# A change to a kernel

A Trainium2 kernel in raw Bass. Each change is traced through the code before it is run; then its result is given, and at the end why.

## The inputs

From the reference program:

~~~python
D_MODEL = 1024
BATCH = 1
SEQ = 1024
DEPTH = 1
DEC_BATCH = 8
DEC_SEQ = 8
PAST_LEN = 4096
PAGE_SIZE = 128
ATTN_HEADS = 4
QK_DIM = 64
V_DIM = 2 * QK_DIM
ATTN_WIDTH = ATTN_HEADS * V_DIM
QK_COLS = ATTN_HEADS * 2 * QK_DIM
ROT_DIM = QK_DIM // 4
ROPE_THETA = 500000.0
Q_BLOCK = 128
RG_WIDTH = D_MODEL - ATTN_WIDTH
RG_BLOCKS = 8
RG_BLOCK_W = RG_WIDTH // RG_BLOCKS
RG_C = 8.0
CONV_WIDTH = 4
MIX_WIDTH = ATTN_WIDTH + RG_WIDTH
IN_WIDTH = 2 * QK_COLS + ATTN_WIDTH + 2 * RG_WIDTH
PEER_HEADS = 8
PEER_KEYS = 128
PEER_EXPERTS = PEER_KEYS * PEER_KEYS
PEER_TOPK = 16
PEER_QHALF = 128
PEER_BLOCK = 128
PLE_DIM = 256
LN_EPS = 1e-5
DEEPNORM_ALPHA = (2.0 * DEPTH) ** 0.25
DEEPNORM_BETA = (8.0 * DEPTH) ** -0.25
kernel_name = 'hybrid_diffattn_rglru_peer_step'
~~~

The reference program's inputs, by name, type and shape:

~~~text
x_prompt: float32 [1, 1024, 1024]
x_sample: float32 [8, 8, 1024]
p_prompt: float32 [1, 1, 1024, 256]
p_sample: float32 [1, 8, 8, 256]
cache_k: float32 [1, 320, 128, 4, 128]
cache_v: float32 [1, 320, 128, 4, 128]
state_h: float32 [1, 8, 512]
state_conv: float32 [1, 8, 3, 512]
page_table: int32 [8, 32]
w_in: float32 [1, 1024, 2560]
lambda_q1: float32 [1, 64]
lambda_k1: float32 [1, 64]
lambda_q2: float32 [1, 64]
lambda_k2: float32 [1, 64]
subln_g: float32 [1, 128]
conv_w: float32 [1, 4, 512]
conv_b: float32 [1, 512]
rg_wa: float32 [1, 8, 64, 64]
rg_ba: float32 [1, 512]
rg_wx: float32 [1, 8, 64, 64]
rg_bx: float32 [1, 512]
rg_lambda: float32 [1, 512]
w_out: float32 [1, 1024, 1024]
ln1_g: float32 [1, 1024]
ln1_b: float32 [1, 1024]
peer_wq: float32 [1, 1024, 2048]
peer_keys: float32 [1, 8, 2, 128, 128]
peer_u: float32 [1, 16384, 1024]
peer_v: float32 [1, 16384, 1024]
ln2_g: float32 [1, 1024]
ln2_b: float32 [1, 1024]
ple_w: float32 [1, 256, 1024]
ple_gate_w: float32 [1, 1024, 1024]
ple_gate_b: float32 [1, 1024]
~~~

## The kernel

This version passes the check below. Parts that the changes do not touch are left out, as marked.

~~~python
import math
from collections import namedtuple
from contextlib import ExitStack
import concourse.bass as bass
from concourse import mybir
F32 = mybir.dt.float32
I32 = mybir.dt.int32
U32 = mybir.dt.uint32
ALU = mybir.AluOpType
BF16 = mybir.dt.bfloat16
ACT = mybir.ActivationFunctionType
AX_X = mybir.AxisListType.X
P = 128
D = 1024
KC = D // P
SEQ = 1024
NT = SEQ // P
DB, DS = 8, 8
SR = DB * DS
PAST, PAGE = 4096, 128
NPG = PAST // PAGE
H, QK, VD = 4, 64, 128
AW = H * VD
RW = D - AW
RC = RW // P
# ... lines 26 to 29 left out
PH, PK, TOPK = 8, 128, 16
NGT = 4
NDT = NT - NGT
NR = 3
# ... lines 34 to 44 left out
        self.eng, self.sem, self.n = eng, sem, 0
    def add(self, ins):
        ins.then_inc(self.sem, 1)
        self.n += 1
# ... lines 49 to 54 left out
def rows(dram, start, n):
    return dram[bass.ds(start, n), :]
def head_of(a, h):
    return a["peer_wq"].rearrange("(k p) n -> p k n", p=P)[:, :, 2 * PK * h:2 * PK * (h + 1)]
def program(nc, a, o):
    top = ExitStack()
    def maker(ctx):
        def sb(name, shape, dt=F32):
            return ctx.enter_context(nc.sbuf_tensor(name, shape, dt))
        def ps(name, shape=(P, 512)):
            return ctx.enter_context(nc.psum_tensor(name, list(shape), F32))
        sems = []
        def sem(name):
            sems.append(nc.alloc_semaphore(name=name))
            return sems[-1]
        def give_back():
            if sems:
                nc.clear_and_free_semaphores(sems)
                nc.all_engine_barrier()
        ctx.callback(give_back)
        return sb, ps, sem
    with top:
        sb, _, sem = maker(top)
        ident = sb("ident", [P, P])
        nlam = sb("nlam", [P, 1])
        g_row = sb("g_row", [P, VD])
        smask = sb("smask", [P, DS])
        cbase = sb("cbase", [P, H * DS])
        hmask = sb("hmask", [P, H])
        sel = sb("sel", [P, H * DS])
        qTs = sb("qTs", [P, H, SR])
        kTs = sb("kTs", [P, H, SR])
        mixS = sb("mixS", [P, KC, SR])
        x1_d = nc.dram_tensor("x1_scratch", (SEQ + SR, D), F32, kind="Internal").ap()
        ffn_d = nc.dram_tensor("ffn_scratch", (NGT * P, D), F32, kind="Internal").ap()
# ... lines 90 to 95 stand in the diff
        s_wq = [sem(f"s_wq{n}") for n in range(NR)]
        room = wq[:].rearrange("p k n -> p (k n)")
        kT, qT, v_all, spare = [room[:, n * 4 * D:(n + 1) * 4 * D] for n in range(4)]
        x1Td = kT.rearrange("p (k t) -> p k t", k=KC)
# ... lines 100 to 102 left out
        with ExitStack() as c1:
            sb1, _, _ = maker(c1)
# ... lines 105 to 109 left out
            mixR = sb1("mixR", [P, RC, SEQ])
            with ExitStack() as c2:
                sb2, _, sem2 = maker(c2)
# ... lines 113 to 116 left out
                def load_w_in(sp):
                    sp.dma_start(xrow, rows(a["x_prompt"], 0, P)).then_inc(s_x, 16)
# ... lines 119 to 129 left out
                constants(nc, a, maker, ident, nlam, g_row, causal, smask, cbase, hmask, sel, rgp, hba, sp4, rope,
                          load_w_in)
                projection(nc, a, o, maker, ident, rgp, hba, sp4, rope, qTs, kTs, mixS, mixR, kT, qT, v_all,
                           w_in, s_w, xrow, s_x, spare, load_w_rest)
            mixA = sb1("mixA", [P, H, SEQ])
            sb1, _, sem1 = maker(c1)
            w_out, g1, b1 = sb1("w_out", [P, KC, D]), sb1("g1", [P, D]), sb1("b1", [P, D])
            s_wo = sem1("s_wo")
            zeros = sb1("zeros", [P, 2 * D])
            def load_w_out(sp):
                wv = a["w_out"].rearrange("(k p) n -> p k n", p=P)
                for k in range(KC):
                    sp.dma_start(w_out[:, k, :], wv[:, k, :]).then_inc(s_wo, 16)
                sp.dma_start(g1[:], a["ln1_g"].to_broadcast([P, D])).then_inc(s_wo, 16)
                sp.dma_start(b1[:], a["ln1_b"].to_broadcast([P, D])).then_inc(s_wo, 16)
            def load_wq(sp):
# ... lines 146 to 153 stand in the diff
        lq = sb("lq", [P, 4, QK])
        raw = sb("raw", [8 * RC, P])
# ... lines 156 to 158 left out
        bank = ps("c_bank")
        bank2 = ps("c_bank2")
# ... lines 161 to 167 left out
        with nc.Block() as block:
            @block.sync
            def _(sp):
                for n, name in enumerate(("lambda_q1", "lambda_k1", "lambda_q2", "lambda_k2")):
                    sp.dma_start(lq[:, n, :], a[name].to_broadcast([P, QK])).then_inc(s_ld, 16)
                sp.dma_start(g_row[:], a["subln_g"].to_broadcast([P, VD])).then_inc(s_ld, 16)
# ... lines 174 to 183 left out
            def _(pool):
                pool.memset(ident[:], 0.0).then_inc(s_pool, 1)
# ... lines 186 to 195 left out
            def _(pe):
                pe.wait_ge(s_pool, 5)
                pe.wait_ge(s_ld, 160)
                pe.transpose(bank[:, 0:8 * RC], raw[:], ident[0:8 * RC, 0:8 * RC]).then_inc(s_pe, 1)
                pe.transpose(bank2[:, 0:DS], smT[:], ident[0:DS, 0:DS]).then_inc(s_pe, 1)
# ... lines 201 to 258 left out
def projection(nc, a, o, maker, ident, rgp, hba, sp4, rope, qTs, kTs, mixS, mixR, kT, qT, v_all,
               w_in, s_w, xrow, s_x, spare, ahead):
    with ExitStack() as ctx:
        sb, ps, sem = maker(ctx)
# ... lines 263 to 284 left out
        B = [ps(f"p_bank{n}") for n in range(8)]
        s_rg = sem("s_rg")
        s_zero = sem("s_zero")
        s_st = sem("s_st")
# ... lines 289 to 296 left out
        with nc.Block() as block:
            @block.sync
            def _(sp):
# ... lines 300 to 305 left out
                sp.dma_start(tail[:, 0, :], a["state_conv"]).then_inc(s_st, 16)
                sp.dma_start(tail[0:DB, 1, :], a["state_h"]).then_inc(s_st, 16)
                def out_tile(t, R, kd, vd, v_src, at):
                    sp.wait_ge(s["rope"], t + 1)
                    sp.dma_start(rows(kd, at, R), qk[0:R, AW:2 * AW]).then_inc(s["kout"], 16)
                    sp.wait_ge(s["vev"], t + 1)
                    sp.dma_start(rows(vd, at, R), v_src).then_inc(s["vout"], 16)
# ... lines 313 to 432 left out
            def _(act):
# ... lines 434 to 438 left out
                def rg_tail(t, R, L, dec_t):
                    G = R // L
# ... lines 441 to 506 left out
            def _(dve):
# ... lines 508 to 513 left out
                def rg_tail(t, R, L, dec_t, inp_t, hb_t, y_dst):
                    G = R // L
# ... lines 516 to 543 left out
                def conv(t, R, L, xr_t, carry):
                    G = R // L
# ... lines 546 to 615 left out
                rg_tail(NT, SR, DS, decs, inps, hbs,
                        lambda c: mixS[:, RC + c, :].rearrange("p (g l) -> p g l", g=DB))
                dve.wait_ge(s["hT"], 2)
                for c in range(RC):
                    ch.add(dve.tensor_copy(cst[:, c, :].rearrange("p (g j) -> p g j", g=DB),
# ... lines 621 to 627 stand in the diff
        qz = sb("qz", [P, NQ, 2, P])
        pm = [spare[:, n * 2 * SEQ:(n + 1) * 2 * SEQ].rearrange("p (m t) -> p m t", m=2) for n in range(2)]
# ... lines 630 to 635 left out
        nb = sb("nb", [P, NT, 2])
        z = sb("z", [P, NT, 2])
        rz = sb("rz", [P, NT, 2])
        ss = sb("ss", [P, 3, H * NT])
        res = [sb(f"res{n}", [P, D]) for n in range(2)]
        S = [ps(f"a_s{m}", (P, 2 * 512)) for m in range(2)]
        TB = [ps(f"a_t{n}") for n in range(2)]
        OB = [ps(f"a_o{n}") for n in range(2)]
        B = [[S[n][:, 512 * h:512 * h + 512] for h in range(2)] for n in range(2)]
        XB = OB
        ln = LayerNorm(sb, sem, "ln1", g1, b1)
        s_res = [sem(f"s_m_res{n}") for n in range(2)]
        s_st = [sem(f"s_m_st{n}") for n in range(2)]
        sx = {n: sem("s_m_" + n) for n in ("mm", "sum", "x1", "ch", "xt", "xe")}
        TILES = list(range(NGT, NT)) + list(range(NGT))
# ... lines 651 to 657 left out
        def wait(eng, sm, value):
            if not isinstance(value, int) or value > 0:
                eng.wait_ge(sm, value)
# ... lines 661 to 668 left out
        with nc.Block() as block:
            @block.sync
            def _(sp):
                def load(g):
                    sp.dma_start(res[g % 2][:], rows(a["x_prompt"], TILES[g] * P, P)).then_inc(s_res[g % 2], 16)
                ahead(sp)
                sp.wait_ge(s["zero"], 2)
                for g in gate_d:
                    flat = g.rearrange("(p e) t -> p (e t)", p=P)
                    for n in range(0, PK * P, 2 * D):
# ... lines 679 to 691 stand in the diff
            def _(pool):
                def take(hd, i):
# ... lines 694 to 713 left out
            def _(pe):
                def scores(hd, i):
                    G = hd * NT + i
# ... lines 717 to 760 left out
                def x1_turn(g):
                    pe.wait_ge(sx["x1"], g + 1)
                    wait(pe, sx["xe"], 2 * g)
                    for h in range(2):
# ... lines 765 to 767 left out
                        last.then_inc(sx["xt"], 1)
                walk(pe, steps)
                pe.wait_ge(s_wo, 16 * (KC + 2))
# ... lines 771 to 773 left out
                for g in range(4):
                    heads_turn(g)
                    if g % 2:
                        half_mix(1, g // 2, mixR, H)
                for g in range(NT):
                    wait(pe, sx["sum"], g - 1)
                    if g > 1:
                        for h in range(2):
                            half_mix(g, h, mixR, H)
                    pe.wait_ge(s["ote"], g + 1)
                    for h in range(2):
                        last = half_mix(g, h, mixA, 0)
                        if h == 1:
                            last.then_inc(sx["mm"], 1)
                        if g == 0:
                            for n in range(4 + 2 * h, 6 + 2 * h):
# ... lines 790 to 795 stand in the diff
                    G = hd * NT + i
                    wait(act, s["w"], G - 1)
                    for m in range(2):
                        act.wait_ge(s["nb"], 2 * G + m + 1)
                        act.activation(pm[i % 2][:, m, 0:(i + 1) * P], S[m][:, 0:(i + 1) * P], ACT.Exp,
# ... lines 801 to 828 left out
                def x1_turned(g):
                    for h in range(2):
                        act.wait_ge(sx["xt"], 2 * g + h + 1)
                        act.activation(x1Td[:, 4 * h:4 * h + 4, g * P:g * P + P],
                                       XB[h][:].rearrange("p (c t) -> p c t", c=4), ACT.Copy).then_inc(sx["xe"], 1)
# ... lines 834 to 838 left out
            def _(dve):
# ... lines 840 to 864 left out
                dve.tensor_copy(ident16[:], ident[:]).then_inc(s["m16"], 1)
# ... lines 866 to 885 left out
                dve.wait_ge(s_wo, 16 * (KC + 2))
                for g in range(NT):
                    n = g % 2
                    dve.wait_ge(s_res[n], 16 * (g // 2 + 1))
                    dve.wait_ge(sx["mm"], g + 1)
# ... lines 891 to 896 left out
                    last.then_inc(sx["sum"], 1)
                    dve.wait_ge(sx["sum"], g + 1)
                    ln.run(dve, chx, g, P, res[n]).then_inc(sx["x1"], 1)
# ... lines 900 to 933 left out
def mix_matmul(pe, banks, mc, w_out, R):
    for h in range(2):
        for k in range(KC):
# ... lines 937 to 943 stand in the diff
    NCH = PK
    NGR = NCH // 4
    UN, NOH, NPB, NRX = 4, 2, 4, 2
    NC = 4 * TOPK + (TOPK - 4) * 4
    NBAT = 2 * PH
    GP = 4
    NG = NPG // GP
    KEYS = PAST + DS
# ... lines 952 to 954 left out
    with ExitStack() as ctx:
        sb, ps, sem = maker(ctx)
# ... lines 957 to 974 left out
        x1n = xb[1]
        facc0 = sb("facc0", [P, D])
        k_room = sb("k_room", [P, 4 * D])
        e_room = sb("e_room", [P, 4 * D])
        w_room = sb("w_room", [P, 8 * D])
        tv, ti, tif = sb("tv", [P, UN, 2, TOPK]), sb("ti", [P, UN, 2, TOPK], U32), sb("tif", [P, UN, 2, TOPK], BF16)
        ts, tpos, tposf = sb("ts", [P, UN, TOPK]), sb("tpos", [P, UN, TOPK], U32), sb("tposf", [P, UN, TOPK], BF16)
        bits, bitsf = sb("bits", [P, 3, UN * TOPK], U32), sb("bitsf", [P, 3, UN * TOPK], BF16)
        first16, iota16 = [sb(f"few16{n}", [P, TOPK], BF16) for n in range(2)]
        difs = [sb(f"dif{n}", [P, UN, TOPK], BF16) for n in range(2)]
        zx = sb("zx", [P, 2, UN])
        iota = sb("iota", [P, PK])
        first, first2 = sb("first", [P, TOPK]), sb("first2", [P, TOPK])
        idx_all = sb("idx_all", [P, NGT + 1, PH, TOPK], I32)
        gt_all = sb("gt_all", [P, NGT + 1, PH, TOPK])
# ... lines 990 to 996 stand in the diff
        ident2 = sb("ident2", [P, SR])
        pcol = sb("pcol", [P, 1])
        idf = sb("idf", [P, UN, TOPK])
        slot_of = sb("slot_of", [P, NSC, PH, TOPK], I32)
# ... lines 1001 to 1009 left out
        sc = [carve([P, UN, 2, PK]) for n in range(2)]
        gd = carve([P, NDT, PH, TOPK])
        i12d = [carve([P, NDT, PH, TOPK]) for n in range(2)]
        i12 = carve([P, 2, UN, TOPK])
        dif, dts, ex = [carve([P, UN, TOPK]) for n in range(3)]
        om = carve([P, VD])
        x1Td = wq[:].rearrange("p k n -> p (k n)")[:, 0:4 * D].rearrange("p (k t) -> p k t", k=KC)
        carve = carver(wq[:].rearrange("p k n -> p (k n)")[:, 4 * D + NR * KC * 2 * PK:])
        S = carve([P, KEYS])
        x1T = [x1Td, v_flat[:, 0:4 * D].rearrange("p (k t) -> p k t", k=KC)]
        eq_flat = carve([P, UN * TOPK * TOPK])
        xn = [v[4], v[5], facc0[:], u[0]]
        sc2, cand = carve([P, 2, PK]), carve([P, UN, NC])
        eq = eq_flat.rearrange("p (u k c) -> p u k c", u=UN, k=TOPK)
        cand2 = eq_flat[:, 0:UN * NC].rearrange("p (u c) -> p u c", u=UN)
        osq = eq_flat[0:H * DS, 0:DB * VD].rearrange("p (b d) -> p b d", b=DB)
        Work = namedtuple("Work", "sc eq cand2 i12 dif dts ex")
        late = carver(k_room[:])
        eq_late = late([P, UN * TOPK * TOPK])
        i12_late, dif_late, dts_late, ex_late = late([P, 2, UN, TOPK]), *[late([P, UN, TOPK]) for n in range(3)]
        sc_late = qTt[1].rearrange("p m t -> p (m t)").rearrange("p (u m k) -> p u m k", u=UN, m=2)
        eq16, eq16_late = [x.bitcast(BF16)[:, 0:UN * TOPK * TOPK].rearrange("p (u k c) -> p u k c", u=UN, k=TOPK)
                           for x in (eq_flat, eq_late)]
        WORK = [Work(sc[n], eq16, cand2, i12, difs[0], dts, ex) for n in range(2)]
        LATE = Work(sc_late, eq16_late,
                    eq_late[:, 0:UN * NC].rearrange("p (u c) -> p u c", u=UN), i12_late, difs[1], dts_late, ex_late)
        def work(e):
            return LATE if e == NBAT else WORK[e % 2]
        jT = facc0[:, 0:4 * P].rearrange("p (n t) -> p n t", n=4)
        sqb = facc0[:, 4 * P:6 * P].rearrange("p (t e) -> p t e", t=2)
        oh = [[u[n][:, m * 512:m * 512 + 512].rearrange("p (t e) -> p t e", t=4) for m in range(2)] for n in range(NOH)]
        gst = v_flat[:, PK * GB:2 * PK * GB]
# ... lines 1042 to 1053 left out
        w_out = w_room.rearrange("p (k n) -> p k n", k=KC)
# ... lines 1055 to 1061 left out
        G = [room([P, NDT, 4, P]) for n in range(2)]
        gA = [room([P, DT]) for n in range(2)]
        Vd = [w_room[:, n * D:(n + 1) * D] for n in range(NVD)]
        acc = k_room[:, 0:NDT * D].rearrange("p (m d) -> p m d", m=NDT)
        WT = [e_room[:, n * 4 * DT:(n + 1) * 4 * DT].rearrange("p (c t) -> p c t", c=4) for n in range(2)]
        wg = wq[:, :, 0:D]
        wp = wq[:, 0:2, D:2 * D]
        gb, b2, g2 = [wq[:, n, D:2 * D] for n in (2, 4, 7)]
        carve = carver(wq[:, 6, D:2 * D])
        pr, prT = [carve([P, PLE]) for n in range(3)], carve([P, PLE // P, P])
        x2 = [w_room[:, n * D:(n + 1) * D] for n in (0, 2, 4)]
        f = [w_room[:, n * D:(n + 1) * D] for n in (1, 3, 5)]
        x2T = [e_room[:, n * D:(n + 1) * D].rearrange("p (k t) -> p k t", k=KC) for n in range(2)]
        ln2 = LayerNorm(sb, sem, "ln2", g2, b2)
        B = [ps(f"e_b{n}") for n in range(8)]
        ACC, QB, TB, KB, SB_, OB = B[0:2], B[2], B[3], B[4:6], B[6], B[7]
        HOT = [B[3], B[7]]
        TQ, AQ, OQ = B[2:4], B[4:6], (B[0:2], B[6:8])
        s_u = [sem(f"s_u{n}") for n in range(NU)]
        s_v = [sem(f"s_v{n}") for n in range(NV)]
        s_ud = [sem(f"s_ud{n}") for n in range(NUD)]
# ... lines 1083 to 1087 left out
        ringS = [(ring[(PH + h) % NR], s_wq[(PH + h) % NR], 16 * ((PH + h) // NR + 1)) for h in range(NR)]
        ringX = [v_flat[:, n * 2 * D:(n + 1) * 2 * D].rearrange("p (k c) -> p k c", k=KC) for n in range(NRX)]
        ringS += [(ringX[n], s_wx[n], 16) for n in range(NRX)]
        ringS += [(room, done, count + 16) for room, done, count in ringS[:PH - NR - NRX]]
# ... lines 1092 to 1098 left out
        s_st = [sem(f"s_st{n}") for n in range(3)]
# ... lines 1100 to 1107 left out
        def wait(eng, sm, value):
            if value > 0:
                eng.wait_ge(sm, value)
        def turned(bank, R):
            return bank[:].rearrange("p (c t) -> p c t", c=4)[:, :, 0:R]
        def load_xn(eng, n):
            eng.dma_start(xn[n], rows(x1_d, n * P, P)).then_inc(s_xn[n], 16)
        def x_turn_pe(pe, n):
# ... lines 1116 to 1119 left out
            for r, (bank, done) in enumerate(((B[2], "xTa"), (B[3], "xTd"))):
                wait(pe, s[done], n)
# ... lines 1122 to 1143 left out
        def q_pe(pe, e, y):
            m, k = y // KC, y % KC
            h, group = BATCH[e]
            if y == 0:
                pe.wait_ge(s_wq[h % NR], 16 * (h // NR + 1))
# ... lines 1149 to 1153 left out
            last = pe.matmul(B[m][:], ring[h % NR][:, k, m * P:m * P + P], x1T[group][:, k, :],
                             start=(k == 0), stop=(k == KC - 1))
# ... lines 1156 to 1162 stand in the diff
            b = h // UN
            room, done, count = ringS[h]
# ... lines 1165 to 1167 left out
            if m == 0:
                pe.wait_ge(done, count)
            if h % UN == 0 and m == 0:
                pe.wait_ge(s["qe"], 2 * (NBAT - 1) + b + 1)
# ... lines 1172 to 1177 left out
        def sample_q_act(act, b):
            act.wait_ge(s["qs"], UN * (b + 1))
            act.wait_ge(s["sc"], 2 * (NBAT - 2) + 2)
            act.activation(qTt[NBAT % 2][:, b, :], B[b][:], ACT.Copy).then_inc(s["qe"], 1)
        def score_pe(pe, e, r):
# ... lines 1183 to 1200 left out
            last.then_inc(s["sc"], 1)
        def score_act(act, e, r):
            R = P
            act.wait_ge(s["sc"], 2 * e + r + 1)
# ... lines 1205 to 1236 left out
        def rank_place_dve(dve, ch, e):
# ... lines 1238 to 1241 left out
            wait(dve, s["ex"], e)
            dve.tensor_tensor(work(e).dts[0:R], ts[0:R], ts[0:R, :, 0:1].to_broadcast(shape), ALU.subtract).then_inc(s["dts"], 1)
            ch.add(dve.tensor_scalar(bits[0:R, 0, :], pos, 6, None, ALU.logical_shift_right))
            ch.add(dve.tensor_scalar(bits[0:R, 1, :], pos, 12, None, ALU.bitwise_and))
            ch.add(dve.tensor_scalar(bits[0:R, 2, :], pos, 15, None, ALU.bitwise_and))
            ch.add(dve.tensor_copy(tposf[0:R], tpos[0:R]))
            ch.add(dve.tensor_tensor(work(e).dif[0:R, :, 1:TOPK], tif[0:R, :, 0, 1:TOPK], tif[0:R, :, 0, 0:TOPK - 1], ALU.subtract))
            ch.add(dve.tensor_copy(work(e).dif[0:R, :, 0:1], tif[0:R, :, 0, 0:1]))
            ch.sync()
            ch.add(dve.tensor_copy(bitsf[0:R], bits[0:R]))
            ch.sync()
            ch.add(dve.tensor_tensor(bitsf[0:R, 0, :], bitsf[0:R, 0, :], bitsf[0:R, 1, :], ALU.mult))
            ch.sync()
            ch.add(dve.tensor_tensor(bitsf[0:R, 2, :], bitsf[0:R, 2, :], bitsf[0:R, 0, :], ALU.subtract))
        def rank_index_dve(dve, ch, e, n):
            R = P
            shape = [R, UN, TOPK, TOPK]
            if n == 0:
                key, rule, ids, val = tposf[0:R], ALU.is_ge, first16[0:R], work(e).dif[0:R]
            else:
                key = bitsf[0:R, 2, :].rearrange("p (u k) -> p u k", u=UN)
                rule, ids, val = ALU.is_equal, iota16[0:R], tif[0:R, :, 1, :]
            h, group = BATCH[e]
            dst = i12d[n][:, :, h, :] if group == 0 else work(e).i12[0:R, n]
            ch.sync()
            ch.add(dve.tensor_tensor(work(e).eq[0:R], key.unsqueeze(3).to_broadcast(shape),
                                     ids.unsqueeze(1).unsqueeze(1).to_broadcast(shape), rule))
            ch.sync()
            ch.add(dve.tensor_tensor(work(e).eq[0:R], work(e).eq[0:R], val.unsqueeze(2).to_broadcast(shape), ALU.mult))
            ch.sync()
            ch.add(dve.tensor_reduce(dst, work(e).eq[0:R], AX_X, ALU.add))
        def rank_gate_act(act, e):
            R = P
            act.wait_ge(s["dts"], e + 1)
            act.activation(work(e).ex[0:R], work(e).dts[0:R], ACT.Exp).then_inc(s["ex"], 1)
        def rank_gate_dve(dve, ch, e):
            R = P
            h, group = BATCH[e]
            if e == NBAT:
                dst, ids = gt_all[:, NGT, 0:UN, :], idx_all[:, NGT, 0:UN, :]
            elif group == 0:
                dst, ids = gd[:, :, h, :], idf[:]
            else:
                dst, ids = gt_all[:, 0:NGT, h, :], idx_all[:, 0:NGT, h, :]
# ... lines 1286 to 1293 left out
            dve.wait_ge(s["ex"], e + 1)
# ... lines 1295 to 1315 left out
        LATE_G = NG + NPB
# ... lines 1317 to 1319 left out
        def page_free(sp, at, n):
            i, r = at // TURNS, at % TURNS
            if r < NG:
                sp.wait_ge(s["ktp"], i * NPG + r * GP + n + 1)
            elif n == 0:
                G = r if r < LATE_G else r + 1
                sp.wait_ge(s["pgfree"], i * NG + G - NG + 1)
        def pages(sp, i, between):
            for G in range(2 * NG):
                between(G)
                at = turn_of(i, G)
                dst, done = (late_pages, s_late) if G == LATE_G else (pg[at % NPB], s_pg[at % NPB])
                src = a["cache_k"] if G < NG else a["cache_v"]
                if G == NG:
                    wait(sp, s["O"], i)
                    sp.dma_start(vnew[:], rows(o["v_sample"], i * DS, DS)).then_inc(s["vn"], 16)
                if G == LATE_G:
                    sp.wait_ge(s["S"], i * (NG + 1) + NG)
                for n in range(GP):
# ... lines 1339 to 1342 left out
                    sp.dma_start(dst[:, n, :], src[bass.ds(page * PAGE, PAGE), :]).then_inc(done, 16)
# ... lines 1344 to 1350 left out
        def queries_act(act, i):
            act.wait_ge(s["S"], i * (NG + 1))
# ... lines 1353 to 1358 left out
            act.activation(kst, kTs[:, :, bass.ds(i * DS, DS)], ACT.Copy).then_inc(s["qst"], 1)
        def page_turn_pe(pe, i, g, n):
            src = page_group(pe, i, g)
            c = g * GP + n
            wait(pe, s["ktpe"], i * NPG + max(c - 1, 0))
# ... lines 1364 to 1366 left out
        def page_turn_act(act, i, g, n):
            c = g * GP + n
            if n == 0:
                act.wait_ge(s["S"], i * (NG + 1) + g)
                if g == 0 and i:
                    act.wait_ge(s["pgfree"], (i - 1) * NG + NPB + 1)
            act.wait_ge(s["ktp"], i * NPG + c + 1)
            act.activation(kTp[:, :, n * P:n * P + P], KB[c % 2][:].rearrange("p (h t) -> p h t", h=H),
                           ACT.Copy).then_inc(s["ktpe"], 1)
        def scores_pe(pe, i, g):
            pe.wait_ge(s["ktpe"], i * NPG + (g + 1) * GP)
# ... lines 1378 to 1383 left out
            last.then_inc(s["S"], 1)
        def scores_act(act, i, g):
            if g == 0:
                act.wait_ge(s["O"], i)
            act.wait_ge(s["S"], i * (NG + 1) + g + 1)
            act.activation(S[:, g * GP * P:(g + 1) * GP * P], SB_[:], ACT.Copy).then_inc(s["Se"], 1)
        def new_keys_pe(pe, i):
# ... lines 1391 to 1394 left out
            last.then_inc(s["S"], 1)
        def new_keys_dve(dve, i):
            dve.wait_ge(s["S"], i * (NG + 1) + NG + 1)
            dve.tensor_tensor(S[:, PAST:KEYS], SB_[:, 0:DS], smask[:], ALU.add).then_inc(s["sn"], 1)
        def softmax_dve(dve, ch, i, part):
# ... lines 1400 to 1405 left out
            else:
                dve.wait_ge(s["sx"], i + 1)
                ch.add(dve.reciprocal(sm[:, 3:4], sm[:, 2:3]))
                ch.sync()
                dve.tensor_scalar(cj[:], cbase[:], sm[:, 3:4], None, ALU.mult).then_inc(s["cj"], 1)
        def softmax_act(act, i):
            act.wait_ge(s["mx"], i + 1)
            act.activation(S, S, ACT.Exp, bias=sm[:, 1:2], scale=QK ** -0.5,
                           accum_out=sm[:, 2:3]).then_inc(s["sx"], 1)
        def weights_pe(pe, i, g):
            if g == 0:
                pe.wait_ge(s["cj"], i + 1)
                pe.wait_ge(s["ktpe"], i * NPG + NPG)
                pe.sem_inc(s["tick"], 1)
                pe.matmul(SB_[0:DS, 0:H * DS], S[:, PAST:KEYS], cj[:], start=True, stop=True).then_inc(s["wn"], 1)
# ... lines 1421 to 1469 left out
        Q_FIRST = 0
        FOLD, O_NORM, O_TURN, O_MIX, S_TURN = MIXED + 1, MIXED + 2, MIXED + 3, MIXED + 6, MIXED + 8
# ... lines 1472 to 1481 left out
        QE = sum(len(qs) for x, qs in QUAD_AT.items() if x <= FOLD)
        MADE_AT = {x: [q + 2 for q in qs if q + 2 < NQUAD] for x, qs in QUAD_AT.items()}
        MADE_AT[SPLIT + 1] = [0, 1]
# ... lines 1485 to 1494 stand in the diff
                if y % KC == KC - 1:
                    Q_DONE[e, y // KC] = x
                step += 1
# ... lines 1498 to 1512 stand in the diff
                    slot, used = first_slot, 0.0
                while used + 1.3 * len(MADE_AT.get(slot, ())) >= 2.5 or (slot < MIXED and slot % SEQ_SLOTS in (16, 17)):
# ... lines 1515 to 1556 left out
        def scatter_pool(pool, h):
            pool.wait_ge(s["tk"], DENSE_AT[h] + 1)
            if h == 0:
                pool.wait_ge(s_gz, 16 * NSC * PK * P // (2 * D))
# ... lines 1561 to 1579 left out
        def quad_dve(dve, q):
# ... lines 1581 to 1584 left out
            dve.tensor_tensor(oh[q % NOH][0], iota[:].unsqueeze(1).to_broadcast(shape),
                              jT[:, 0, 4 * q:4 * q + 4].unsqueeze(2).to_broadcast(shape), ALU.is_equal).then_inc(s["oh1"], 1)
# ... lines 1587 to 1617 left out
        def quad_act(act, q):
# ... lines 1619 to 1624 left out
            if n == GB // 4 - 1:
                act.wait_ge(s["ge"], q + 1)
                act.dma_start(rows(hot_d, b * PK, PK), gst).then_inc(s_gst, 16)
# ... lines 1628 to 1633 left out
        def norm_dve(dve, ch):
# ... lines 1635 to 1649 left out
            dve.tensor_tensor(oS, oS, g_row[0:H * DS].unsqueeze(1).to_broadcast(wide), ALU.mult).then_inc(s["on"], 1)
# ... lines 1651 to 1658 left out
        def mix_turn_dve(dve):
            dve.wait_ge(s["ot"], 1)
            dve.tensor_copy(mixS[:, 0:H, :].rearrange("p h (b q) -> p h b q", b=DB),
                            SB_[:, 0:DB * H * DS].rearrange("p (b h q) -> p h b q", b=DB, h=H)).then_inc(s["sum"], 1)
        def mix_pe(pe):
            pe.wait_ge(s["sum"], 1)
            pe.wait_ge(s["wo"], 16 * KC)
            mix_matmul(pe, KB, mixS, w_out, SR).then_inc(s["mm"], 1)
# ... lines 1667 to 1689 left out
        def first_pe(pe, x):
# ... lines 1691 to 1705 left out
            step = {FOLD: fold_pe, O_TURN: mix_turn_pe, O_MIX: mix_pe, S_TURN: sample_turn_pe}.get(x)
# ... lines 1707 to 1712 left out
        def first_act(act, x):
# ... lines 1714 to 1728 left out
            if S_Q <= x < S_Q + PH - NR - NRX:
                act.wait_ge(s["qs"], x - S_Q + 1)
                room, done, _ = ringS[x - S_Q]
# ... lines 1732 to 1740 left out
            step = {O_NORM: norm_act, O_MIX + 1: lambda act: ln.deviation(act, 0, SR), S_TURN: sample_turn_act}.get(x)
# ... lines 1742 to 1940 left out
        def load_x(sp, t):
# ... lines 1942 to 1944 left out
            else:
                for h in range(2):
                    sp.dma_start(xb[t % 2][h * SR:(h + 1) * SR, :], rows(x1_d, SEQ, SR)).then_inc(s_xb[t % 2], 16)
        def store_f(sp, t):
            sp.wait_ge(s["vfree"], TOPK * PH * (t + 1))
            sp.dma_start(rows(ffn_d, t * P, P), facc[t % 2][:]).then_inc(s_fst[t % 2], 16)
# ... lines 1951 to 1959 left out
        def out_load(sp, q):
# ... lines 1961 to 1964 left out
            sp.dma_start(row(q)[0:R, :], rows(x1_d, T * P, R)).then_inc(s_in[n], 16)
            if T < NGT - 1:
                sp.wait_ge(s_fst[T % 2], 16 * (T // 2 + 1))
                if q > 2:
                    sp.wait_ge(s_st[n], 16 * (q // 3))
                sp.dma_start(f[n][0:R, :], rows(ffn_d, T * P, R)).then_inc(s_in[n], 16)
        def out_load_p(sp, q):
# ... lines 1972 to 1976 left out
            sp.dma_start(pr[n][0:R, :], rows(src, at, R)).then_inc(s_pr[n], 16)
        def out_store(sp, q):
# ... lines 1979 to 1982 left out
            sp.dma_start(rows(dst, at, R), f[n][0:R, :]).then_inc(s_st[n], 16)
        def loaded(q):
            return sum(32 if ORDER[p] < NGT - 1 else 16 for p in range(q % 3, q + 1, 3) if p)
        def out_turn_pe(pe, q):
            R = rows_at(q)
            if q == 0:
                pe.wait_ge(s["dTe"], 2 * NCH)
                pe.wait_ge(s["dO"], 2 * NDT * (NGR - 1))
# ... lines 1991 to 1997 left out
        def out_turn_act(act, q):
            R = rows_at(q)
            if q == 0:
                act.wait_ge(s["dO"], 2 * NDT * (NGR - 1))
# ... lines 2002 to 2005 left out
        def out_turn_p_pe(pe, q):
            R, n = rows_at(q), q % 3
            if q == 0:
                pe.wait_ge(s["dadd"], 2 * NGR * NDT)
# ... lines 2010 to 2063 left out
        def out_norm_dve(dve, ch, q):
# ... lines 2065 to 2068 left out
            elif T < NT:
                dve.wait_ge(s["dadd"], 2 * NGR * NDT)
# ... lines 2071 to 2081 left out
        def out_bias_dve(dve, q, h):
# ... lines 2083 to 2088 left out
            if h == 0:
                wait(dve, s_st[n], 16 * (q // 3))
# ... lines 2091 to 2103 left out
                                     op0=ALU.mult, op1=ALU.add).then_inc(s["y"], 1)
        with nc.Block() as block:
            @block.sync
            def _(sp):
                def rows_between(G):
                    if G == 1:
                        kv = a["peer_keys"].rearrange("(g q p) d -> g p q d", q=8, p=P)
                        for g in range(2):
                            sp.dma_start(v[6 + g].rearrange("p (q d) -> p q d", q=8), kv[g]).then_inc(s["kr"], 16)
                        for n in range(2):
                            load_xn(sp, n)
# ... lines 2115 to 2122 stand in the diff
                sp.dma_start(x1n[0:SR, :], a["x_sample"]).then_inc(s["x1"], 16)
                sp.dma_start(ln.g[0:SR, :], a["ln1_g"].to_broadcast([SR, D])).then_inc(s["xg"], 16)
                sp.dma_start(ln.b[0:SR, :], a["ln1_b"].to_broadcast([SR, D])).then_inc(s["xg"], 16)
                wv = a["w_out"].rearrange("(k p) n -> p k n", p=P)
                for k in range(KC):
                    if k == 6:
                        sp.wait_ge(s["ot"], 1)
                    sp.dma_start(w_out[:, k, :], wv[:, k, :]).then_inc(s["wo"], 16)
                sp.wait_ge(s["xst"], 1)
                sp.dma_start(rows(x1_d, SEQ, SR), x1n[0:SR, :]).then_inc(s["xs"], 16)
# ... lines 2133 to 2139 left out
                    load_v(sp, c)
                load_x(sp, 1)
                load_g(sp, 0)
            @block.gpsimd
            def _(pool):
                pool.memset(qst, 0.0)
                pool.iota(iota[:], pattern=[[1, PK]], base=0, channel_multiplier=0,
                          allow_small_or_imprecise_dtypes=True).then_inc(s["zero"], 1)
                pool.iota(pcol[:], pattern=[[0, 1]], base=0, channel_multiplier=1,
                          allow_small_or_imprecise_dtypes=True).then_inc(s["zero"], 1)
# ... lines 2150 to 2161 left out
            def _(dve):
                ch = Chain(dve, s["ch"])
                dve.wait_ge(s["zero"], 2)
                ch.add(dve.tensor_tensor(ident2[:], ident[:, 0:SR], ident[:, SR:P], ALU.add))
                ch.add(dve.tensor_scalar(first[:], iota[:, 0:TOPK], float(TOPK), None, ALU.mult))
                ch.add(dve.tensor_scalar(first2[:], iota[:, 0:TOPK], 4.0, 48.0, ALU.mult, ALU.add))
                ch.sync()
                ch.add(dve.tensor_tensor(first16[:], first[:], first2[:], ALU.min))
                ch.add(dve.tensor_copy(iota16[:], iota[:, 0:TOPK]))
                for x in range(SLOTS):
                    first_dve(dve, ch, x)
                ch.restart()
        END = NPOS + TOPK + LAG
        LAST = NCH + WEIGH - 1
        SUM_AT, DEV_AT, SCALE_AT, SHIFT_AT = 125, 126, 127, NCH + 2
        TAIL = start_of(NCH + 1)
        with nc.Block() as block:
            @block.sync
            def _(sp):
                for x in range(NCH):
                    slot_sp(sp, x)
                    if x == 16:
                        sp.wait_ge(s["tk"], NBAT + 1)
# ... lines 2185 to 2190 left out
                sp.wait_ge(s["dO"], 2 * NDT * (NGR - 1))
# ... lines 2192 to 2202 left out
                sp.wait_ge(s["dO"], 2 * NDT * NGR)
# ... lines 2204 to 2210 left out
                for n in range(3):
                    sp.wait_ge(s_st[n], 16 * len(range(n, NQ, 3)))
# ... lines 2213 to 2356 left out
~~~

## The check

Each version is built for the chip and then run in the instruction-level simulator with its race detector on. The run must end, and the outputs must be finite and agree with the reference within bounds. A version can fail by a data race, a semaphore race, a deadlock, NaN or inf, wrong values, a read of memory that it has not written, or a refusal by the build. The simulator fills memory that was never written with NaN and refuses most reads of bytes that still belong to an earlier tile. The race detector takes semaphore waits and drains, with what follows from them, as order. Queue order serves between TensorE's matmuls and transposes, except in the row-tile case below; on another engine it does not order a compute instruction's write after an earlier compute instruction's read, whatever the distance. It also counts as data races, when nothing orders them, two engines on one PSUM bank and 32-partition quadrant, reads included; two matmuls from different row tiles of one tiling mode into one bank and quadrant; and two Pool instructions in which different Q7 cores both read or both write the same 16 partitions, the cores being counted from each operand's start partition. A wait on an engine's compute instruction covers its earlier compute instructions. Most reads of SBUF or PSUM bytes last written under another tensor's name are refused, padding included.

## Change 1, to the kernel above

~~~diff
--- before.py
+++ after.py
@@ -90,6 +90,8 @@
         gate_d = [nc.dram_tensor(f"gate_scratch{n}", (PK * PK, P), F32, kind="Internal").ap() for n in range(NSC)]
         hot_d = nc.dram_tensor("gate_hot", (P // GB * PK, PK * GB), F32, kind="Internal").ap()
         s_gz = sem("s_gz")
+        pt = sb("pt", [1, DB * PAST // PAGE], I32)
+        s_pt, s_x1st = sem("s_pt"), sem("s_x1st")
         wq = sb("wq", [P, KC, 2 * PH * PK])
         ring = [wq[:].rearrange("p k n -> p (k n)")[:, 4 * D + n * KC * 2 * PK:4 * D + (n + 1) * KC * 2 * PK]
                 .rearrange("p (k c) -> p k c", k=KC) for n in range(NR)]
@@ -146,8 +148,9 @@
                 for h in range(NR):
                     sp.dma_start(ring[h], head_of(a, h)).then_inc(s_wq[h], 16)
             prompt_attention_mix(nc, a, maker, ident, nlam, g_row, causal, kT, qT, v_all, mixA, spare, load_w_out, zeros,
-                                 gate_d, s_gz, mixR, x1_d, w_out, g1, b1, s_wo, load_wq, x1Td)
-        peer(nc, a, o, maker, ident, cbase, smask, hmask, sel, g_row, qTs, kTs, mixS, x1_d, ffn_d, gate_d, hot_d, s_gz, wq, ring, s_wq)
+                                 gate_d, s_gz, mixR, x1_d, w_out, g1, b1, s_wo, load_wq, x1Td, ring, s_wq, pt, s_pt, s_x1st)
+        peer(nc, a, o, maker, ident, cbase, smask, hmask, sel, g_row, qTs, kTs, mixS, x1_d, ffn_d, gate_d, hot_d, s_gz, wq, ring, s_wq, pt, s_pt,
+             s_x1st)
 def constants(nc, a, maker, ident, nlam, g_row, causal, smask, cbase, hmask, sel, rgp, hba, sp4, rope, ahead):
     with ExitStack() as ctx:
         sb, ps, sem = maker(ctx)
@@ -621,7 +624,7 @@
                                            xrs[:, c, :, DS:DS + CW - 1]))
                 dve.tensor_copy(hst[:], hbs[:, :, :, DS:DS + 1].rearrange("p c g o -> p c (g o)")).then_inc(s["stc"], 1)
 def prompt_attention_mix(nc, a, maker, ident, nlam, g_row, causal, kT, qT, v_all, mixA, spare, ahead, zeros, gate_d, s_gz,
-                         mixR, x1_d, w_out, g1, b1, s_wo, load_wq, x1Td):
+                         mixR, x1_d, w_out, g1, b1, s_wo, load_wq, x1Td, ring, s_wq, pt, s_pt, s_x1st):
     with ExitStack() as ctx:
         sb, ps, sem = maker(ctx)
         NQ = 4
@@ -679,13 +682,15 @@
                         sp.dma_start(flat[:, n:n + 2 * D], zeros[:]).then_inc(s_gz, 16)
                 for g in range(2):
                     load(g)
+                sp.dma_start(pt[:], a["page_table"]).then_inc(s_pt, 16)
                 sp.wait_ge(s["o"], H * NT)
                 load_wq(sp)
                 for g in range(NT):
                     sp.wait_ge(sx["x1"], g + 1)
-                    sp.dma_start(rows(x1_d, TILES[g] * P, P), res[g % 2][:]).then_inc(s_st[g % 2], 16)
-                    sp.wait_ge(s_st[g % 2], 16 * (g // 2 + 1))
+                    done = s_st[g % 2] if g + 2 < NT else s_x1st
+                    sp.dma_start(rows(x1_d, TILES[g] * P, P), res[g % 2][:]).then_inc(done, 16)
                     if g + 2 < NT:
+                        sp.wait_ge(done, 16 * (g // 2 + 1))
                         sp.wait_ge(sx["xt"], 2 * min(g + 1, NDT))
                         load(g + 2)
             @block.gpsimd
@@ -790,6 +795,13 @@
                                 heads_turn(n)
                     if 0 <= g - 1 < NDT:
                         x1_turn(g - 1)
+                pe.wait_ge(sx["sum"], NT - 1)
+                pe.wait_ge(sx["xe"], 2 * NDT)
+                pe.wait_ge(s_wq[0], 16)
+                for m in range(2):
+                    for k in range(KC):
+                        pe.matmul(B[0][m], ring[0][:, k, m * P:m * P + P], x1Td[:, k, :],
+                                  start=(k == 0), stop=(k == KC - 1))
             @block.scalar
             def _(act):
                 def exps(hd, i):
@@ -937,7 +949,7 @@
             last = pe.matmul(banks[h][0:R, :], mc[:, k, 0:R], w_out[:, k, h * 512:h * 512 + 512],
                              start=(k == 0), stop=(k == KC - 1))
     return last
-def peer(nc, a, o, maker, ident, cbase, smask, hmask, sel, g_row, qTs, kTs, mixS, x1_d, ffn_d, gate_d, hot_d, s_gz, wq, ring, s_wq):
+def peer(nc, a, o, maker, ident, cbase, smask, hmask, sel, g_row, qTs, kTs, mixS, x1_d, ffn_d, gate_d, hot_d, s_gz, wq, ring, s_wq, pt, s_pt, s_x1st):
     NU, NV, NUD, NVD = 4, 8, 3, 8
     LAG, WEIGH = 7, 5
     DT = NDT * P
@@ -990,7 +1002,6 @@
         act16 = [sb(f"act{n}", [P, TOPK]) for n in range(2)]
         gi = [sb(f"gi{n}", [P, TOPK]) for n in range(2)]
         w16 = [sb(f"w16{n}", [P, TOPK]) for n in range(2)]
-        pt = sb("pt", [1, DB * NPG], I32)
         sm = sb("sm", [P, 4])
         cj = sb("cj", [P, H * DS])
         rs = sb("rs", [H * DS, 3, DB])
@@ -1156,7 +1167,7 @@
             if k == KC - 1:
                 last.then_inc(s["q"], 1)
         def q_act(act, e, m):
-            act.wait_ge(s["q"], 2 * e + m + 1)
+            wait(act, s["q"], 2 * (e - 1) + m + 1)
             wait(act, s["sc"], 2 * (e - 2) + 2)
             act.activation(qTt[e % 2][:, m, :], B[m][:], ACT.Copy).then_inc(s["qe"], 1)
         def sample_q_pe(pe, h, m):
@@ -1485,10 +1496,11 @@
         S_Q = S_TURN + 1
         S_SCORE = S_Q + 9
         Q_AT, Q_DONE = {}, {}
-        x, step = Q_FIRST, 0
+        Q_DONE[0, 0] = Q_DONE[0, 1] = 0
+        x, step = Q_FIRST, 2 * KC
         while step < NBAT * 2 * KC:
             c = x % SEQ_SLOTS
-            n = 8 if x < 2 else 0 if x < 8 else 3 if 16 <= c < 20 else 0 if c % 8 == 7 or c in (3, 11, 27) else 1
+            n = 2 if x < 5 else 0 if x < 8 else 3 if 16 <= c < 20 else 0 if c % 8 == 7 or c in (3, 11, 27) else 1
             for _ in range(min(n, NBAT * 2 * KC - step)):
                 e, y = step // (2 * KC), step % (2 * KC)
                 Q_AT.setdefault(x, []).append((e, y))
@@ -1498,15 +1510,15 @@
             x += 1
         Q_OUT, SCORE_AT, SCORED_AT, RANK, EXP_AT = {}, {}, {}, {}, {}
         for (e, m), x in Q_DONE.items():
-            Q_OUT[x + 1] = (e, m)
+            Q_OUT[x + 1 if e else m] = (e, m)
         for e in range(NBAT + 1):
             for r in range(2):
-                x = Q_DONE[e, 1] + 2 + 2 * r if e < NBAT else S_SCORE + r
+                x = (Q_DONE[e, 1] + 2 + 2 * r if e else 4 + r) if e < NBAT else S_SCORE + r
                 SCORE_AT[x], SCORED_AT[x + 1] = (e, r), (e, r)
         COST = {"top": 1.6, "pairs": 2.0, "best": 1.5, "place": 1.7, "index": 3.7, "gate": 1.4}
         slot, used = 0, 0.0
         for e in range(NBAT):
-            ready = Q_DONE[e, 1] + 4
+            ready = Q_DONE[e, 1] + 4 if e else 5
             for name, n in RANK_STEPS:
                 first_slot = ready + (2 if name == "top" and n >= 4 else 0)
                 if slot < first_slot:
@@ -2115,8 +2127,7 @@
                     if G == 2:
                         for n in range(2, UN):
                             load_xn(sp, n)
-                sp.dma_start(pt[:], a["page_table"]).then_inc(s["pt"], 16)
-                sp.wait_ge(s["pt"], 16)
+                sp.wait_ge(s_pt, 16)
                 for i in range(DB):
                     pages(sp, i, rows_between if i == 0 else lambda G: None)
                 sp.wait_ge(s["O"], DB)
~~~

### Trace

1. The hunks in order.
   - Top level: `pt` ([1, 256] I32) and semaphores `s_pt`, `s_x1st` are allocated in `program`.
   - Both calls and both signatures gain names. `prompt_attention_mix` now gets `ring`, `s_wq`, `pt`, `s_pt`, `s_x1st`; `peer` gets `pt`, `s_pt`, `s_x1st`.
   - Attention sync: the page table loads there. The last two x1 stores increment `s_x1st`, and the store wait moves under `if g + 2 < NT`.
   - Attention PE: 16 added matmuls write `B[0][0]` and `B[0][1]`, the two halves of PSUM tensor `a_s0`.
   - `peer`: the local `pt` goes. `q_act` waits on `s["q"]` for one batch less. The query, score and rank schedules start batch 0 at fixed slots.
   - `peer` sync: the page-table load goes, and `s["pt"]` becomes `s_pt`.

2. `pt`: the shape `DB * PAST // PAGE` is 8*4096//128 = 256, equal to the old `DB * NPG` = 8*32. The name stays alive from its load to its uses. `sp.dma_start(pt[:], a["page_table"]).then_inc(s_pt, 16)` is met by `sp.wait_ge(s_pt, 16)` before `pages`. Only one DMA increments `s_pt`, so 16 means that the load landed. The SBUF space only moves from one scope to another.

3. Are the operands of the added matmuls ready? `x1_turned` copies turned rows into `x1Td` on ScalarE, incrementing `sx["xe"]` twice per tile. Four tiles (NDT = 8 - 4) give 8, and `pe.wait_ge(sx["xe"], 2 * NDT)` asks for 8. `ring[0]` is loaded by one DMA on `s_wq[0]`, and `pe.wait_ge(s_wq[0], 16)` covers it. The later sample reload counts on from 16 in `ringS`, and no clear is printed. Inputs are ordered.

4. Are the banks free? The tile loop runs g = 0..7 with results alternating over two pairs; the body of `half_mix` is left out. `wait(pe, sx["sum"], g - 1)` implies reuse of a pair two tiles later, so pair 0 was last used by g = 6. `pe.wait_ge(sx["sum"], NT - 1)` asks for 7, which is the sum of g = 6 done. The sum of g = 7 uses pair 1, the other tensor. The turns use `XB = OB`. No collision is seen here.

5. Are the matmuls themselves legal? `k` runs 0..7 with `start=(k == 0)`; each output is [128, 512] fp32, exactly one 2 KiB bank. The second m works in the next bank, so its first matmul cannot clear the bits of the first group, as the Trainium skill's PSUM page gives the bank as the free extent of a zero region. The accumulation is correct. No semaphore increment is attached; completion before `peer` would have to come from the block end and barrier between the functions.

6. Who reads that result? In `peer`, `Q_OUT[x + 1 if e else m]` gives `Q_OUT[0] = (0, 0)` and `Q_OUT[1] = (0, 1)`. `q_act(act, 0, m)` evaluates `wait(act, s["q"], 2 * (0 - 1) + m + 1)`, that is -1 and 0, so no wait is emitted. Then comes `act.activation(qTt[e % 2][:, m, :], B[m][:], ACT.Copy)`. There, `B = [ps(f"e_b{n}") for n in range(8)]`.

7. Does `e_b0` hold what the matmuls wrote, under that name? The attention's `S = [ps(f"a_s{m}", (P, 2 * 512)) ...]` is entered on that function's own `ExitStack`, and is released at its end. `peer` enters new tensors `e_b0` and `e_b1`. No instruction writes them for batch 0: the schedule loop starts at `step = 2 * KC` = 16, so the first `Q_AT` entry is (1, 0), and `q_pe` for e = 0 never runs. If the allocator returns the same banks, the bytes were last written as `a_s0`, and the check refuses such a read. If it returns other banks, they also lack a write under `e_b0` and the values are not the queries. Contrast `x1Td` and `ring`, which both scopes reach through the single top-level tensor `wq`.

8. Could a batch-1 write come first and hide this? PE at slots 0..4 issues two steps a slot, and batch 1 with m = 0 uses `B[0]`. The lines 1149 to 1153 that may hold its wait are left out. Either case does not repair batch 0: a wait on `s["qe"]` leaves the bank unwritten, and no wait means a race with the read.

9. The semaphore counts: batch 1 now increments `s["q"]` to 1 and 2, and `q_act(1, m)` waits for m + 1, so they agree. `s["qe"]` still gets two from batch 0, so `2 * (NBAT - 1) + b + 1` keeps its meaning. Batch 0 scores at slots 4 and 5, after copies at 0 and 1; batch 1 with m = 0 finishes at x = 3 and m = 1 at x = 14. No cycle appears.

10. The moved store wait: for g = 6 and 7 the store increments `s_x1st`, and the loop no longer waits. `TILES[6]` and `TILES[7]` are 2 and 3, so rows 256..511 of `x1_d` are in flight. `peer` receives `s_x1st`, yet no added line waits on it, and unchanged lines of `peer` could not have named it. `load_xn(sp, n)` for n = 2, 3 at `G == 2` reads those rows with only `dma_start`. The Trainium skill's DMA page says that two DMAs on one engine or queue are not ordered and only the completion semaphore is. So a second fault stands, a DRAM race; `res` can also be reused while those stores read it. Whether the block end waits for DMAs is not printed.

11. Ranking. The read of `e_b0` is at slot 0 without a semaphore wait of its own on the producer, and is wrong under any schedule. The unordered x1 reads come after the pages of groups 0 and 1 have been issued. The first is expected to stop the run as a read of another tensor's bytes; the race is the nearest alternative.

Verdict before the run: it reads memory that it has not written, or goes out of bounds (chance of passing: 4 in 100).

### Result

The version failed with a data race.

~~~text
RaceCondition: Single-core race (core 0)
WRITE(iota) without proper synchronization with prior op READ(res1) that updates s_x1st to 32, but this WRITE only waited on s_x1st >= 0. The prior op is SDMA packets on HWDGE queue of SP (qSPDynamicHW) engines 0,1,2,3,4,5,6,7,8,9,10,11,12,13,14,15 (#122 on engine 0).
Prior Instruction I-1272 :  SP DMACopy wait:S[s_m_x1]>=8 out=[dt.float32@x1_scratch_set+393216:[[1024, 128], [1, 1024]]] in=[dt.float32@res1_set:[[1024, 128], [1, 1024]]] queue=qSPDynamicHW mode=Copy oob_is_err=True cce_op=AluOpType.bypass single_packet=False ant_dge_precooked=True  update:S[s_x1st]+=16
Current Instruction I-11870 :  PL Iota out=[dt.float32@iota_set:[[128, 128], [1, 128]]] pattern=[[1, 128]] base=0 channel_multiplier=0  update:S[s_e_zero]++1
~~~

## Trying a fix

Step 10 found it: I-1272 stores `res1` on `s_x1st`, and I-11870 writes `iota` there with `s_x1st >= 0`. The Pool, ScalarE and SP streams need 32; VectorE follows `s["zero"]`. Step 7's bank needs one name across both functions.

~~~diff
--- before.py
+++ after.py
@@ -75,5 +75,5 @@
         return sb, ps, sem
     with top:
-        sb, _, sem = maker(top)
+        sb, ps, sem = maker(top)
         ident = sb("ident", [P, P])
         nlam = sb("nlam", [P, 1])
@@ -135,4 +135,5 @@
                            w_in, s_w, xrow, s_x, spare, load_w_rest)
             mixA = sb1("mixA", [P, H, SEQ])
+            carried = ps("q_carried", (P, 2 * 512))
             sb1, _, sem1 = maker(c1)
             w_out, g1, b1 = sb1("w_out", [P, KC, D]), sb1("g1", [P, D]), sb1("b1", [P, D])
@@ -149,7 +150,7 @@
                     sp.dma_start(ring[h], head_of(a, h)).then_inc(s_wq[h], 16)
             prompt_attention_mix(nc, a, maker, ident, nlam, g_row, causal, kT, qT, v_all, mixA, spare, load_w_out, zeros,
-                                 gate_d, s_gz, mixR, x1_d, w_out, g1, b1, s_wo, load_wq, x1Td, ring, s_wq, pt, s_pt, s_x1st)
+                                 gate_d, s_gz, mixR, x1_d, w_out, g1, b1, s_wo, load_wq, x1Td, ring, s_wq, pt, s_pt, s_x1st, carried)
         peer(nc, a, o, maker, ident, cbase, smask, hmask, sel, g_row, qTs, kTs, mixS, x1_d, ffn_d, gate_d, hot_d, s_gz, wq, ring, s_wq, pt, s_pt,
-             s_x1st)
+             s_x1st, carried)
 def constants(nc, a, maker, ident, nlam, g_row, causal, smask, cbase, hmask, sel, rgp, hba, sp4, rope, ahead):
     with ExitStack() as ctx:
@@ -625,5 +626,5 @@
                 dve.tensor_copy(hst[:], hbs[:, :, :, DS:DS + 1].rearrange("p c g o -> p c (g o)")).then_inc(s["stc"], 1)
 def prompt_attention_mix(nc, a, maker, ident, nlam, g_row, causal, kT, qT, v_all, mixA, spare, ahead, zeros, gate_d, s_gz,
-                         mixR, x1_d, w_out, g1, b1, s_wo, load_wq, x1Td, ring, s_wq, pt, s_pt, s_x1st):
+                         mixR, x1_d, w_out, g1, b1, s_wo, load_wq, x1Td, ring, s_wq, pt, s_pt, s_x1st, carried):
     with ExitStack() as ctx:
         sb, ps, sem = maker(ctx)
@@ -642,5 +643,5 @@
         ss = sb("ss", [P, 3, H * NT])
         res = [sb(f"res{n}", [P, D]) for n in range(2)]
-        S = [ps(f"a_s{m}", (P, 2 * 512)) for m in range(2)]
+        S = [carried, ps("a_s1", (P, 2 * 512))]
         TB = [ps(f"a_t{n}") for n in range(2)]
         OB = [ps(f"a_o{n}") for n in range(2)]
@@ -950,5 +951,6 @@
                              start=(k == 0), stop=(k == KC - 1))
     return last
-def peer(nc, a, o, maker, ident, cbase, smask, hmask, sel, g_row, qTs, kTs, mixS, x1_d, ffn_d, gate_d, hot_d, s_gz, wq, ring, s_wq, pt, s_pt, s_x1st):
+def peer(nc, a, o, maker, ident, cbase, smask, hmask, sel, g_row, qTs, kTs, mixS, x1_d, ffn_d, gate_d, hot_d, s_gz, wq, ring, s_wq, pt, s_pt, s_x1st,
+         carried):
     NU, NV, NUD, NVD = 4, 8, 3, 8
     LAG, WEIGH = 7, 5
@@ -1085,5 +1087,5 @@
         x2T = [e_room[:, n * D:(n + 1) * D].rearrange("p (k t) -> p k t", k=KC) for n in range(2)]
         ln2 = LayerNorm(sb, sem, "ln2", g2, b2)
-        B = [ps(f"e_b{n}") for n in range(8)]
+        B = [carried[:, 512 * n:512 * n + 512] for n in range(2)] + [ps(f"e_b{n}") for n in range(2, 8)]
         ACC, QB, TB, KB, SB_, OB = B[0:2], B[2], B[3], B[4:6], B[6], B[7]
         HOT = [B[3], B[7]]
@@ -1724,4 +1726,6 @@
             act.dma_start(ring[f % NR], head_of(a, (f + NR) % PH)).then_inc(s_wq[f % NR], 16)
         def first_act(act, x):
+            if x == 0:
+                act.wait_ge(s_x1st, 32)
             for n in X_TURN_AT.get(x, ()):
                 x_turn_act(act, n)
@@ -2129,4 +2133,5 @@
                             load_xn(sp, n)
                 sp.wait_ge(s_pt, 16)
+                sp.wait_ge(s_x1st, 32)
                 for i in range(DB):
                     pages(sp, i, rows_between if i == 0 else lambda G: None)
@@ -2154,4 +2159,5 @@
             @block.gpsimd
             def _(pool):
+                pool.wait_ge(s_x1st, 32)
                 pool.memset(qst, 0.0)
                 pool.iota(iota[:], pattern=[[1, PK]], base=0, channel_multiplier=0,
~~~

Two stores add 16 each, so 32 means both have read `res0` and `res1` and written their rows; both are issued in the attention block, before `peer`, so no wait can stall. `q_carried` takes two banks, leaving six for each function. Risks are left-out lines: a `B` use that needs a tensor rather than a view, the wait of batch 1 on the first two banks, and hidden faults in the shifted schedule. Chance of passing: 66 in 100.

The patched version passed the check.

The pass shows that the patched version is ordered in the simulator; it was not run on a chip. The Pool wait cures the named race. The cause says that the streams "need 32", but the message shows this only for Pool: the ScalarE wait and the SP wait as early as the page loads guess at left-out placement and may be stricter than needed. No run tested `q_carried` alone.

## Why change 1 failed

Rule: leaving a block does not complete a DMA that SP issued in it; a wait for its full semaphore count shows that it has completed. The message shows the first half, the Trainium skill's DMA page the second.

Before the change, `sp.wait_ge(s_st[g % 2], 16 * (g // 2 + 1))` held for every g, so the block could not end before its last stores had landed.

A chip is exposed too: an early overwrite would put iota values in stored x1 rows. How often is not run.

The trace in hindsight. Step 11 went wrong. Step 10 had already written that "`res` can also be reused while those stores read it", but did not look for the first new writer. Step 11 then ranked only the late DRAM read against "The read of `e_b0` is at slot 0". The Pool block's first two instructions stand in the printed code with no wait, ahead of any slot on that engine.

Step 10's other race, `load_xn` reading rows 256..511, was real by the code; in the patched version `sp.wait_ge(s_x1st, 32)` before `pages` closes it.

The `e_b0` refusal of step 7 did not show in the failing run, whose message names another pair. Its "other banks" branch gives no way out, since `a_s`, `a_t` and `a_o` fill all eight banks, so that `e_b0` can only take a bank that belonged to one of them. The try treats the refusal as real: `q_carried` is one top-level tensor that both functions use, so the patched version cannot show whether the refusal would have come.

To carry over. When a change removes or moves the wait on a scope's last DMAs, find on each engine and queue of the next scope the first writer that can receive a DMA's source bytes, as well as the first reader or writer of its destination, and see that each is ordered after the full completion count, by its own wait or by one that it follows.
